# A change to a kernel

A Trainium2 kernel in raw Bass. Each change is traced through the code before it is run; then its result is given, and at the end why.

## The inputs

From the reference program:

~~~python
D_MODEL = 1024
BATCH = 1
SEQ = 256
DEPTH = 2
N_MEM = 256
EPS = 1e-6
Q_BLOCK = 128
FFN_DIM = 2816
A_HEADS = 4
A_Q_LORA = 384
A_KV_LORA = 256
A_NOPE = 128
A_ROPE = 64
A_V = 128
ROPE_BASE = 10000.0
B_HEADS = 4
B_HEAD_DIM = 128
B_WIDTH = B_HEADS * B_HEAD_DIM
B_CONV = 4
B_CHUNK = 128
C_HEADS = 8
C_Q_LORA = 384
C_KV_LORA = 256
C_NOPE = 128
C_V = 128
IDX_HEADS = 8
IDX_DIM = 64
TOPK_MAX = 256
X_HEADS = 4
X_HEAD_DIM = 128
AB_IN = A_Q_LORA + A_KV_LORA + A_ROPE + 3 * B_WIDTH
AB_SPLITS = (A_Q_LORA, A_Q_LORA + A_KV_LORA, A_Q_LORA + A_KV_LORA + A_ROPE,
             A_Q_LORA + A_KV_LORA + A_ROPE + B_WIDTH, A_Q_LORA + A_KV_LORA + A_ROPE + 2 * B_WIDTH)
AB_MIX = A_HEADS * A_V + B_WIDTH
C_IN = C_Q_LORA + C_KV_LORA + IDX_HEADS * IDX_DIM + IDX_DIM + IDX_HEADS
C_SPLITS = (C_Q_LORA, C_Q_LORA + C_KV_LORA, C_Q_LORA + C_KV_LORA + IDX_HEADS * IDX_DIM,
            C_Q_LORA + C_KV_LORA + IDX_HEADS * IDX_DIM + IDX_DIM)
N_EVEN = (DEPTH + 1) // 2
~~~

The reference program's inputs, by name, type and shape:

~~~text
x: float32 [1, 256, 1024]
mem: float32 [1, 256, 1024]
positions: int32 [1, 256]
norm_g: float32 [2, 8, 1024]
mem_norm_g: float32 [2, 1024]
ffn_w_gate: float32 [2, 2, 1024, 2816]
ffn_w_up: float32 [2, 2, 1024, 2816]
ffn_w_down: float32 [2, 2, 2816, 1024]
xa_wq: float32 [2, 1024, 512]
xa_wk: float32 [2, 1024, 512]
xa_wv: float32 [2, 1024, 512]
xa_wo: float32 [2, 512, 1024]
ab_w_in: float32 [1, 1024, 2240]
ab_w_out: float32 [1, 1024, 1024]
mla_cq_g: float32 [1, 384]
mla_ckv_g: float32 [1, 256]
mla_w_uq: float32 [1, 384, 768]
mla_w_ukv: float32 [1, 256, 1024]
ml_conv_w: float32 [1, 4, 512]
ml_conv_b: float32 [1, 512]
ml_wq: float32 [1, 4, 128, 128]
ml_wk: float32 [1, 4, 128, 128]
ml_w_gates: float32 [1, 1536, 8]
ml_b_gates: float32 [1, 8]
ml_gn_g: float32 [1, 512]
ml_skip: float32 [1, 512]
c_w_in: float32 [1, 1024, 1224]
c_w_out: float32 [1, 1024, 1024]
c_cq_g: float32 [1, 384]
c_ckv_g: float32 [1, 256]
c_w_uq: float32 [1, 384, 1024]
c_w_uk: float32 [1, 8, 256, 128]
c_w_uv: float32 [1, 8, 256, 128]
~~~

## The kernel

This version passes the check below. Parts that the changes do not touch are left out, as marked.

~~~python
import numpy as np
import concourse.bass as bass
from concourse import mybir
from contextlib import ExitStack
F32, F32R, I32 = mybir.dt.float32, mybir.dt.float32r, mybir.dt.int32
ALU, ACT, AX = mybir.AluOpType, mybir.ActivationFunctionType, mybir.AxisListType
P = 128
TOK, D, L = 256, 1024, 2
NT, KT = TOK // P, D // P
FF = 2816
PAIRS = FF // (2 * P)
EPS = 1e-6
# ... lines 13 to 30 left out
def weight_chunks(A):
# ... lines 32 to 36 left out
    def fill(s):
        if s in FILL:
            n, l, i = FILL[s][1], int(FILL[s][2]), int(FILL[s][4])
            add(FILL[s], A[f'xa_w{n}'][l, i])
# ... lines 41 to 68 left out
    add("og.0", cols(w, *AB_COLS[7][1:]))
    add("ua", cols(A['mla_w_uq'][0], 4 * HD, 4 * (HD + ROPE)),
        *(A[n][0].rearrange("h p n -> p h n") for n in ('ml_wq', 'ml_wk')), split=False)
    add("og.1", cols(w, *AB_COLS[8][1:]))
    rows("abo", A['ab_w_out'][0])
# ... lines 74 to 88 left out
AB_COLS = [("ab.0", 0, 256), ("ab.1", 256, 512), ("ab.2", 512, 704), ("xm.0", 704, 960), ("xm.1", 960, 1216),
           ("vm.0", 1216, 1472), ("vm.1", 1472, 1728), ("og.0", 1728, 1984), ("og.1", 1984, 2240)]
# ... lines 91 to 95 left out
UNITS += [("xa1", t, i) for t in range(NT) for i in range(2)]
FILL = {3: (0, 0), 4: (0, 1), 5: (1, 0), 6: (1, 1), 7: (2, 0)}
DSA_SPLITS = {1: "co.1", 3: "co.2", 5: "co.3"}
FILL = {1: "xk0.0", 2: "xk0.1", 3: "xk1.0", 4: "xk1.1", 6: "xv1.0"}
XA_FILL = [["xv0.0", "xv0.1"], ["xv1.1"]]
def key_tiles(u):
    kind, t, _ = UNITS[u]
    return NT if kind[:2] == "xa" else t + 1
def units_of(key):
    return [u for u, unit in enumerate(UNITS) if unit[0] == key]
def bank_uses():
    out = []
    def fill(s):
        if s in FILL:
            out.append(FILL[s])
    def ffn(s):
        fill(s)
        out.extend(f"{w}{s}.{p}{j}" for p in range(PAIRS) for w in "GU" for j in "ab")
    def names(text):
        out.extend(text.split())
    def cross(l, s):
        u = units_of(f"xa{l}")
        fill(s)
        xv = XA_FILL[l]
        out.extend([f"xq{l}.0", f"xq{l}.1", f"score{u[0]}", f"score{u[1]}"] +
                   [f"score{u[2]}", xv[0], f"pT{u[0]}"] +
                   xv[1:] + [f"pT{u[1]}", f"score{u[3]}", f"pv{u[0]}", f"pv{u[1]}",
                    f"pT{u[2]}", f"pT{u[3]}", f"pv{u[2]}", f"pv{u[3]}"])
    ffn(0)
    out.insert(out.index(f"G0.{PAIRS - 1}a"), "mrow")
# ... lines 126 to 132 stand in the diff
    ffn(4)
    fill(5)
    names("c.0 c.1 c.2 qi.0 kiT qi.1")
    out.extend(SPARSE.format(*units_of("dsa")).split())
    cross(1, 6)
    ffn(7)
    return out
RELEVANCE = [(0, 0), (0, 1), (1, 0), (1, 1), (0, 2), (0, 3), (1, 2), (1, 3)]
SPARSE = """
    rel0.0 rel0.1 rel1.0 rel1.1 ccqT.0 ccqT.1 cckvT rel0.2 rel0.3 cuq.0.0 rel1.2 rel1.3 cuk.0 cuq.0.1
    score{0} cuk.1 cuv.0.0 score{1} cuq.1.0 pT{0} cuk.2 cuv.1.0 pv{0} score{2} pT{1} cuq.1.1 cuk.3 pv{1} cuv.0.1
    score{3} pT{2} cuv.1.1 pv{2} score{4} pT{3} pv{3} score{5} pT{4} score{6} pv{4} pT{5} score{7} pv{5} pT{6}
    pv{6} pT{7} pv{7}"""
NORMS = ["pre0", "m", "post0", "pre1", "cq", "ckv", "post1", "pre2", "post2", "pre3", "post3", "pre4", "post4",
         "pre5", "ccq", "cckv", "post5", "pre6", "post6", "pre7", "post7"]
NORM_WIDTH = {"cq": QL, "ccq": QL, "ckv": KVL, "cckv": KVL}
FFNS = {0: 0, 3: 1, 4: 2, 7: 3}
RAW_INPUT = (0, 2, 3, 4, 5, 6, 7)
CROSSES = (2, 6)
LAST_USE = {"ua": "mk.1", "uqn": "uqn.1", "ukv": "v.1", "ca": "cuq.1.1", "cb": "cuv.1.1"}
UNSPLIT = ("ua", "ca", "cb")
IN_STAGE = {"xm.0": 1, "xv0.1": 2, "xv1.1": 6}
PAIRED = {"vm.0": "vm.1", "xv0.0": "xv0.1"}
RESIDENT = {"uqr": ("ua", 0), "mwq": ("ua", 1), "mwk": ("ua", 2), "cuq.0": ("ca", 0), "cuq.1": ("ca", 1), "cuk_0": ("ca", 2), "cuk_1": ("cb", 0), "cuv_0": ("cb", 1),
            "cuv_1": ("cb", 2)}
def build(nc, A, out):
    ctx = ExitStack()
    with ctx:
        def sb(name, shape, dt=F32):
            return ctx.enter_context(nc.sbuf_tensor(name, shape, dt))
# ... lines 163 to 176 left out
        KTs = sb("KTs", [P, 8, TOK])
# ... lines 178 to 258 left out
        scT = vmT.rearrange("p h n -> p (h n)").rearrange("p (t h n) -> p t h n", t=NT, h=4)
        sq = flat(V[:, 1, :, :]).rearrange("p (g n) -> p g n", g=8)
        state = flat(mkT)[:, 0:520].rearrange("p (h n) -> p h n", h=4)
# ... lines 262 to 268 left out
        C = {c[0]: n for n, c in enumerate(chunks)}
# ... lines 270 to 287 left out
        split_hi = sem("split_hi")
        memory_hi_half = sem("memory_hi_half")
# ... lines 290 to 353 left out
        def full(name):
            n = T[name]
            return bank_full[n % BANKS], n // BANKS + 1
# ... lines 357 to 403 left out
        def used(c):
# ... lines 405 to 407 left out
            return full(name + "b" if name[0] in "GU" else PAIRED.get(name, LAST_USE.get(name, name)))
# ... lines 409 to 426 left out
        def query_scale(u):
            kind, t, _ = UNITS[u]
            n = norm_no[f"pre{CROSSES[int(kind[2])]}"]
            return rstd[:, n, t:t + 1]
        LAST = {s: C[f"D{s}.{PAIRS - 1}"] for s in FFNS}
        LAST.update({1: C["abo.3"], 2: C["xo0.1"], 5: C["co.3"], 6: C["xo1.1"]})
# ... lines 433 to 438 left out
        def _(sp):
# ... lines 440 to 451 left out
            def load(c, src=None, i=0):
                if slot_before[c]:
                    sp.wait_ge(split_lo, slot_before[c] + 3 * TURN * i)
                if chunks[c][0] in ("D3.0", "D7.0"):
                    sp.wait_ge(*full(f"score{units_of('xa0' if chunks[c][0] == 'D3.0' else 'xa1')[3]}"))
# ... lines 457 to 505 left out
            while c < len(chunks):
# ... lines 507 to 509 left out
                else:
# ... lines 511 to 513 left out
                    elif name != "cb":
# ... lines 515 to 526 left out
        def _(pool):
# ... lines 528 to 539 left out
            def rms(name, t):
# ... lines 541 to 543 left out
                f = 4.0 if post and sub in FFNS else float(HD) if name[:3] == "pre" and sub in CROSSES else 1.0
# ... lines 545 to 579 left out
            for s in range(SUBS):
# ... lines 581 to 584 left out
                elif s in FFNS:
                    pool.wait_ge(g_lo_done, FFNS[s] * PAIRS + 2)
                else:
                    pool.wait_ge(prob_done, units_of(f"xa{CROSSES.index(s)}")[0] + 1)
# ... lines 589 to 610 left out
        def _(pe):
# ... lines 612 to 643 left out
            def token_terms_by_part(c, o, t, gate=None):
                k_, n = size(c)
                pe.wait_ge(split_hi, n_split[c])
# ... lines 647 to 664 left out
            def first_features(name, s):
                c = C[name]
                pe.wait_ge(split_hi, n_split[c])
# ... lines 668 to 690 left out
            def first_gate(name, s):
                c = C[name]
                pe.wait_ge(split_hi, n_split[c])
# ... lines 694 to 750 left out
            def first_up(name):
# ... lines 752 to 754 left out
                pe.wait_ge(split_hi, n_split[c])
# ... lines 756 to 766 left out
            def gate_or_up(name, i=0):
# ... lines 768 to 770 left out
                pe.wait_ge(split_hi, n_split[c] + 3 * TURN * i)
# ... lines 772 to 783 left out
            def gate_and_up(gate, up, i=0):
                outs = []
                for name in (gate, up):
                    c = C[name]
                    hi = w_hi[:, c % RING, :].rearrange("p (k n) -> p k n", k=KT)
                    pe.wait_ge(split_hi, n_split[c] + 3 * TURN * i)
# ... lines 790 to 838 left out
            def fill(s, half, out_=None):
                if s not in FILL:
                    return
                name = FILL[s]
# ... lines 843 to 901 left out
            def down_by_part(c, a_hi, a_lo):
                k_, n = size(c)
                hi, lo = (w[:, c % RING, 0:k_ * n].rearrange("p (k n) -> p k n", k=k_) for w in (w_hi, w_lo))
                pe.wait_ge(split_hi, n_split[c])
# ... lines 906 to 926 left out
            def down_0_by_part(c, a_hi, a_lo, final):
                k_, n = size(c)
                hi, lo = (w[:, c % RING, 0:k_ * n].rearrange("p (k n) -> p k n", k=k_) for w in (w_hi, w_lo))
                pe.wait_ge(split_hi, n_split[c])
# ... lines 931 to 942 left out
            def last_downs_1(pair, s, first=False, ready=None):
                for half in range(2):
                    for n, (c, a_hi, a_lo) in enumerate(pair):
# ... lines 946 to 953 left out
                        elif final:
# ... lines 955 to 974 left out
            def ffn(s):
# ... lines 976 to 1001 left out
                if s == 0:
                    g0, u0 = C["G0.0"], C["U0.0"]
                    n = len(STEPS)
                    by_steps("G0.0", STEPS, [(first_h_lo, q + 1) for q in range(n)],
                             [(first_w_hi, q + 1) for q in range(n - 1)] + [(split_hi, n_split[g0])],
                             [(first_w_lo, q + 1) for q in range(n - 1)] + [(split_lo, n_split[g0])])
                    by_steps("U0.0", [(0, 4), (4, 8)], [None, None], [(up_hi, 1), (split_hi, n_split[u0])],
                             [(up_lo, 1), (split_lo, n_split[u0])])
                elif s == 7:
# ... lines 1011 to 1088 left out
            def cross(l, s):
                u0, u1, u2, u3 = units_of(f"xa{l}")
# ... lines 1091 to 1112 left out
                scores(u3)
# ... lines 1114 to 1120 left out
                def third_values():
                    prob_transposes(u3)
                    values(u2)
                last_downs_0(pair, True, ready=lambda: ready(f"pv{u1}"), between=third_values)
                values(u3)
                ready(f"pv{u2}")
                last_downs_1(pair, s, True, ready=lambda: ready(f"pv{u3}"))
# ... lines 1128 to 1204 left out
            out_ = take("gT")
            for k, f in enumerate(feats):
                q = 32 * (k % 4)
                last = nc.tensor.matmul(out_[q:q + 32, 0:TOK], w_gates[:, k, :], f, start=(k < 4), stop=(k >= 8))
            filled("gT", last)
            for name in ("uqn.0", "uqn.1", "kT.0", "kT.1", "rT.0", "rT.1"):
                ready(name)
            scores(0)
            scores(1)
            ready("gT")
            out_ = take("gates")
            for t in range(NT):
                last = nc.tensor.matmul(out_[:, 8 * t:8 * t + 8], gT[:, P * t:P * (t + 1)], gate_pick[:, 0:8],
                                        start=True, stop=True)
            filled("gates", last)
            feature_major("og.0", h_hi, h_lo)
            prob_transposes(0)
            prob_transposes(1)
            pe.wait_ge(lf_done, 1)
            lf = small[:, 2:4, 0:4]
            up("cum", [(slice(0, 4), [(upper[:, :], lf[:, 0, :])]), (slice(4, 8), [(upper[:, :], lf[:, 1, :])]),
                       (slice(8, 12), [(ones[:, :], lf[:, 0, :])])])
            scores(2)
            scores(3)
            pe.wait_ge(gate_rows, 1)
            for t in range(NT):
                transposes(f"arow.{t}", [small[:, 10 + t, h:h + 1].to_broadcast([P, P]) for h in range(4)])
            feature_major("og.1", h_hi, h_lo)
            ready("v.0")
# ... lines 1234 to 1248 stand in the diff
                ready(f"S.{t}")
                transposes(f"scT.{t}", [sc[:, t, h, :] for h in range(4)])
            ready("state.0")
            ready("state.1")
            for i in range(2):
                up(f"qc.{i}", [(slice(256 * j, 256 * j + HD + 2),
                                [(mqT[:, 2 * i + j, P:2 * P], state[:, 2 * i + j, :])]) for j in range(2)])
            def numerators(t):
                ready(f"scT.{t}")
                for i in range(2):
                    up(f"num{t}.{i}", [(slice(256 * j, 256 * j + HD + 2),
                                              [(scT[:, t, 2 * i + j, :], vaug[:, t, 2 * i + j, :])])
                                             for j in range(2)])
            numerators(0)
            numerators(1)
            ready("pv3")
            down_rows("abo", 0, True)
            rows = (h_hi[:, 2:4], h_lo[:, 2:4], False, False)
            down_tile(C["abo.1"], 0, *rows)
            for i in range(2):
                pe.wait_ge(hn_done, i + 1)
                transposes(f"hnT.{i}", [hh[:, 4 * t + 2 * i + j, :] for j in range(2) for t in range(NT)])
            down_tile(C["abo.1"], 1, *rows).then_inc(down_done, 1)
            pe.wait_ge(out_f, 1)
            (c0, *a0), (c1, *a1) = last_rows("abo", 4)
            down_tile(c0, 0, *a0, False, False)
            pe.wait_ge(out_f, 2)
            down_0_by_part(c1, *a1, True).then_inc(y0_full, 1)
            last_downs_1(last_rows("abo", 4), 1)
# ... lines 1278 to 1328 left out
            def output_rows(i, t):
# ... lines 1330 to 1337 left out
                elif i == 3:
# ... lines 1339 to 1391 left out
            ffn(7)
            assert next(order, None) is None
        @block.scalar
        def _(act):
            done = [0]
            nxt = [0]
            def link(ins):
                done[0] += 1
                ins.then_inc(act_chain, 1)
                act.wait_ge(act_chain, done[0])
            def hi_half(c, i=0):
                k, n = size(c)
                act.wait_ge(*landed(c, i))
                name = chunks[c][0]
                if not isinstance(i, int) and name[0] == "G":
                    act.wait_ge(down_done, n_down[c + 2] - 2 + TURN * i)
                elif c >= RING:
                    s, v = used(c - RING)
                    act.wait_ge(s, v + (0 if s is down_done else 4 * TURN // BANKS) * i)
                if name[:2] in ("xk", "xv"):
                    for j in range(KT):
                        o = slice(n * j, n * (j + 1))
                        ins = nc.scalar.activation(w_hi[:, c % RING, o], raw_at(c)[:, o], ACT.Copy,
                                                   scale=mem_gain(name, j))
                    ins.then_inc(split_hi, 1)
                    return
                nc.scalar.activation(w_hi[:, c % RING, 0:k * n], raw_at(c)[:, 0:k * n], ACT.Copy)\
                    .then_inc(split_hi, 1)
            def split_to(c):
                while nxt[0] <= min(c, len(chunks) - 1):
# ... lines 1422 to 1437 stand in the diff
                    .then_inc(freed[name][0], 1)
            def square(name, t, src, half=0, unread=junk):
                before = squares[name] - (2 if half == 0 and name[:4] == "post" else 1)
                if before:
                    act.wait_ge(square_done[t], before)
                n = norm_no[name]
                nc.scalar.activation(unread[:, t, 0:src.shape[-1]], src, ACT.Square, accum_out=ss[:, n, t, half:half + 1])\
                    .then_inc(square_done[t], 1)
            def input_hi(s, t, halves=(0, 1)):
                for k in [4 * half + j for half in halves for j in range(4)]:
                    if quarters(s, t) and k % 2 == 0:
                        act.wait_ge(turned[t], 2 * (s - 1) + pieces_before(s) + k // 2 + 1)
                    elif k % 4 == 0:
                        act.wait_ge(turned[t], 2 * (s - 1) + (pieces_before(s) if t else 0) + k // 4 + 1)
                    ins = nc.scalar.activation(h_hi[:, k, P * t:P * (t + 1)], turned_at(s, t, k), ACT.Copy,
                                               scale=gain(s, k))
                    if k % 4 == 3 or quarters(s, t) and k % 2:
                        ins.then_inc(h_hi_done, 1)
            def square_half(s, last, t, half):
                act.wait_ge(*output_rows(s, t, half))
                square(f"post{s}", t, y[:, t, 512 * half:512 * (half + 1)], half)
            def boundary(s, last):
                fill = s + 1 in FILL
                split_to(last + 1)
                if s not in CROSSES and s != 5:
                    square_half(s, last, 0, 0)
                    square_half(s, last, 0, 1)
                if s + 1 == SUBS:
                    square_half(s, last, 1, 0)
                    square_half(s, last, 1, 1)
                elif s + 1 not in RAW_INPUT:
# ... lines 1469 to 1471 left out
                    square_half(s, last, 1, 0)
                    square_half(s, last, 1, 1)
# ... lines 1474 to 1477 left out
                    if fill:
                        evacuate_memory(FILL[s + 1])
                    input_hi(s + 1, 1)
                else:
                    if fill or s == 6:
                        split_to(last + 2)
                    square_half(s, last, 1, 0)
                    if s == 3:
                        square_half(s, last, 1, 1)
                    input_hi(s + 1, 0, [0])
                    if s + 1 in MIXERS:
                        input_hi(s + 1, 0, [1])
                        square_half(s, last, 1, 1)
                        split_to(last + 2)
                    elif s == 6:
                        input_hi(s + 1, 0, [1])
                        square_half(s, last, 1, 1)
                    else:
                        if s != 3:
                            square_half(s, last, 1, 1)
# ... lines 1498 to 1505 left out
                    if fill:
                        evacuate_memory(FILL[s + 1])
# ... lines 1508 to 1586 left out
            def output_hi(u):
                kind, t, pair = UNITS[u]
                act.wait_ge(*full(f"pv{u}"))
                nc.scalar.activation(h_hi[:, 2 * pair:2 * pair + 2, P * t:P * (t + 1)],
                                     bank(f"pv{u}")[:, 0:2 * P].rearrange("p (h n) -> p h n", h=2), ACT.Copy)\
                    .then_inc(o_hi_done, 1)
            def evacuate_memory(name):
# ... lines 1594 to 1596 left out
                elif name[2] == "0":
                    assert C["xv0.0"] % RING < C["xv0.1"] % RING
                    evacuate(name, XV[:, i, :])
                else:
                    evacuate(name, XV[:, :, 256 * i:256 * (i + 1)], bank(name).rearrange("p (t n) -> p t n", t=NT))
            def cross(l, s):
                u0, u1, u2, u3 = units_of(f"xa{l}")
                xv = XA_FILL[l]
                split_to(C[xv[0]])
                evacuate(f"xq{l}.0", QT[:, 0:2, :].rearrange("p h n -> p (h n)"))
                split_to(C[xv[0]] + 1)
                evacuate(f"xq{l}.1", QT[:, 2:4, :].rearrange("p h n -> p (h n)"))
                exps(u0)
                exps(u1)
                split_to(C[xv[0]] + 2)
                if l:
                    prob_copy(u0)
                    exps(u2)
                    evacuate_memory(xv[0])
                    prob_copy(u1)
                else:
                    evacuate_memory(xv[0])
                    prob_copy(u0)
                    exps(u2)
                split_to(C[f"xo{l}.1"])
                for name in xv[1:]:
                    evacuate_memory(name)
                if not l:
                    prob_copy(u1)
                output_hi(u0)
                output_hi(u1)
                prob_copy(u2)
# ... lines 1629 to 1645 stand in the diff
                for k in range(k0, k1):
                    nc.scalar.activation(h_hi[:, k, :], first_x(n, k), ACT.Copy, scale=first_gain[:, k:k + 1])\
                        .then_inc(first_h_hi, 1)
                nc.scalar.activation(w_hi[:, 0, TOK * k0:TOK * k1], first_w(n), ACT.Copy)\
                    .then_inc(split_hi if k1 == KT else first_w_hi, 1)
            for half in range(2):
                act.wait_ge(*(landed(1) if half else (first_up_load, 16)))
                o = slice(CH // 2 * half, CH // 2 * (half + 1))
                nc.scalar.activation(w_hi[:, 1, o], raw_at(1)[:, o], ACT.Copy).then_inc(split_hi if half else up_hi, 1)
            nxt[0] = 2
            split_to(2)
            for t in range(NT):
                act.wait_ge(x_load[t], 16)
                square("pre0", t, x[:, t, :])
            split_to(3)
            ffn(0)
            for i, (name, c0, c1) in enumerate(AB_COLS[:3]):
                split_to(C[name] + 2)
                lo, hi = 256 * i, min(c1, QL + KVL)
                src = bank(name).rearrange("p (t n) -> p t n", t=NT)
                act.wait_ge(*full(name))
                if c1 > hi:
                    nc.scalar.activation(rin[:, :, 4, :], src[:, :, hi - c0:c1 - c0], ACT.Copy)
                nc.scalar.activation(lat[:, :, lo:hi], src[:, :, lo - c0:hi - c0], ACT.Copy)\
                    .then_inc(freed[name][0], 1)
                if i == 0:
                    act.wait_ge(sin_args, 1)
                    nc.scalar.activation(ang[:, 2:4].rearrange("p a t n -> p (a t n)"),
                                         ang[:, 0:2].rearrange("p a t n -> p (a t n)"), ACT.Sin).then_inc(sin_done, 1)
            act.wait_ge(*freed["ab.1"])
# ... lines 1676 to 1684 left out
            def mlstm_values(i):
                act.wait_ge(*full(f"vm.{i}"))
# ... lines 1687 to 1693 left out
            for name, k in (("cqT.0", 0), ("cqT.1", 2), ("ckvT", 3)):
                n = 1 if name == "cqT.1" else 2
                act.wait_ge(*full(name))
# ... lines 1697 to 1708 left out
            split_to(C["og.0"])
# ... lines 1710 to 1712 left out
            split_to(C["og.1"])
            for t in range(NT):
                evacuate(f"v.{t}", V[:, 0, t, :])
            for i in range(2):
                act.wait_ge(*full(f"uqr.{i}"))
# ... lines 1718 to 1726 left out
            evacuate("rT.0", qrT[:, :, :].rearrange("p h n -> p (h n)"))
            evacuate("rT.1", krT[:, :, :].rearrange("p h n -> p (h n)"))
            evacuate("ktok", ktok.rearrange("p h n -> p (h n)"))
            evacuate("gT", gT, bank("gT")[:, 0:TOK])
            split_to(C["abo.0"])
            exps(0)
            exps(1)
            act.wait_ge(gate_abs, 1)
            link(nc.scalar.activation(small[:, 4:6, 0:4], small[:, 4:6, 0:4], ACT.Exp, scale=-1.0))
            nc.scalar.activation(small[:, 6:8, 0:4], small[:, 4:6, 0:4], ACT.Ln, bias=1.0).then_inc(gate_exp, 1)
            def output_gate(i):
                evacuate(f"og.{i}", ogT[:, 2 * i:2 * i + 2, :].rearrange("p h n -> p (h n)"))
            output_gate(0)
            prob_copy(0)
            prob_copy(1)
            exps(2)
            exps(3)
            split_to(C["abo.1"])
            act.wait_ge(key_decay_in, 1)
            nc.scalar.activation(small[:, 23, 0:4], small[:, 21, 0:4], ACT.Exp).then_inc(key_decay_done, 1)
            for t in range(NT):
                act.wait_ge(dm_done, t + 1)
                nc.scalar.activation(Dm[:, t].rearrange("p h n -> p (h n)"), Dm[:, t].rearrange("p h n -> p (h n)"),
                                     ACT.Exp).then_inc(decay_done, 1)
                if t == 0:
                    output_gate(1)
                    output_hi(0)
                    output_hi(1)
                    prob_copy(2)
                    prob_copy(3)
# ... lines 1757 to 1770 stand in the diff
                    h = 2 * i + j
                    ins = nc.scalar.activation(qcs[:, h, :], bank(f"qc.{i}")[:, 256 * j:256 * j + HD + 2], ACT.Copy,
                                               scale=small[:, 18, 4 + h:5 + h])
                ins.then_inc(freed[f"qc.{i}"][0], 1)
            act.wait_ge(mean_done, 1)
            for g in range(8):
                ins = nc.scalar.activation(sq[:, g, :], nd[:, g // 4, g % 4, 0:HD], ACT.Square,
                                           bias=small[:, 21, g:g + 1], accum_out=small[:, 22, g:g + 1])
            ins.then_inc(dev_done, 1)
            act.wait_ge(*freed["og.1"])
            og = ogT[:, :, :].rearrange("p h n -> p (h n)")
            nc.scalar.activation(og, og, ACT.Sigmoid).then_inc(og_done, 1)
            split_to(C["abo.3"])
            for i in range(2):
                act.wait_ge(out_hi, i + 1)
                nc.scalar.activation(h_hi[:, 4 + 2 * i:6 + 2 * i, :], otmp[:, 2 * i:2 * i + 2, :], ACT.Copy)\
                    .then_inc(o_hi_done, 1)
            boundary(1, C["abo.3"])
            cross(0, 2)
            ffn(3)
            ffn(4)
            for i in range(2):
                split_to(C[f"c.{i}"] + 2)
                evacuate(f"c.{i}", lat[:, :, 256 * i:256 * (i + 1)],
                         bank(f"c.{i}").rearrange("p (t n) -> p t n", t=NT))
            split_to(C["c.2"] + 2)
            act.wait_ge(*freed["c.1"])
            act.wait_ge(*freed["c.2"])
            for name, a, b in (("ccq", 0, QL), ("cckv", QL, QL + KVL)):
# ... lines 1800 to 1816 left out
            for name, k in (("ccqT.0", 0), ("ccqT.1", 2), ("cckvT", 3)):
                n = 1 if name == "ccqT.1" else 2
                act.wait_ge(*full(name))
# ... lines 1820 to 1846 left out
            output_hi(us[0])
# ... lines 1848 to 1852 left out
            output_hi(us[1])
# ... lines 1854 to 1857 left out
            output_hi(us[2])
# ... lines 1859 to 1861 left out
            output_hi(us[3])
# ... lines 1863 to 1867 left out
            output_hi(us[4])
            output_hi(us[5])
            exps(us[7])
            prob_copy(us[6])
            square_half(5, C["co.3"], 0, 0)
            square_half(5, C["co.3"], 0, 1)
            output_hi(us[6])
            prob_copy(us[7])
            split_to(C["co.3"] + 1)
            output_hi(us[7])
# ... lines 1878 to 1880 left out
        def mlstm_and_mla(dve, link, split_to, lo_part, row_max, normalise, output_lo):
# ... lines 1882 to 1890 left out
            dve.wait_ge(*full("gates"))
# ... lines 1892 to 1904 left out
            split_to(C["abo.0"])
            dve.wait_ge(*full("cum"))
# ... lines 1907 to 1914 left out
            def state_scores(t):
                name = f"S.{t}"
                dve.wait_ge(decay_done, t + 1)
                dve.wait_ge(*full(name))
                nc.vector.scalar_tensor_tensor(sc[:, t], bank(name).rearrange("p (h n) -> p h n", h=4), HD ** -0.5,
                                               Dm[:, t], ALU.mult, ALU.mult).then_inc(freed[name][0], 1)
            tri = cmask[:, 0, 0:P].unsqueeze(1).to_broadcast([P, 4, P])
            for t in range(NT):
                name = f"arow.{t}"
                if t == 0:
                    dve.wait_ge(*full(name))
                    row = bank(name).rearrange("p (h n) -> p h n", h=4)
                    link(nc.vector.tensor_reduce(w0, row, AX.X, ALU.max))
                    nc.vector.tensor_tensor(Dm[:, t], row, tri, ALU.add).then_inc(freed[name][0], 1)
                else:
                    output_lo(0)
                    output_lo(1)
                    state_scores(0)
                dve.wait_ge(*freed[name])
                link(nc.vector.tensor_reduce(mj[:, t, :], Dm[:, t], AX.X, ALU.max))
                if t == 0:
                    link(nc.vector.tensor_scalar(w0, w0, 0.0, None, ALU.max))
                    nc.vector.tensor_tensor(sm[:, 21, 0:4], a_[:, 0, :], w0, ALU.subtract).then_inc(key_decay_in, 1)
                    link(nc.vector.tensor_tensor(mnew, btot, w0, ALU.add))
                    link(nc.vector.tensor_scalar(mj[:, 0, :], mj[:, 0, :], 0.0, None, ALU.max))
                else:
                    link(nc.vector.tensor_tensor(mj[:, 1, :], mj[:, 1, :], mnew, ALU.max))
                nc.vector.tensor_tensor(Dm[:, t], Dm[:, t], heads(mj[:, t, :]), ALU.subtract).then_inc(dm_done, 1)
                if t == 0:
                    dve.wait_ge(*full("arow.1"))
                    nc.vector.tensor_tensor(Dm[:, 1], bank("arow.1").rearrange("p (h n) -> p h n", h=4), tri, ALU.add)                        .then_inc(freed["arow.1"][0], 1)
                    normalise(2)
                    normalise(3)
                    dve.wait_ge(key_decay_done, 1)
                    dve.wait_ge(*freed["ktok"])
                    nc.vector.scalar_tensor_tensor(kw, ktok, HD ** -0.5, heads(sm[:, 23, 0:4]), ALU.mult, ALU.mult)\
                        .then_inc(kw_done, 1)
            ex = sm[:, 16:18, :]
            nc.vector.tensor_tensor(ex[:, 0, 4:8], mnew, mj[:, 1, :], ALU.subtract)
# ... lines 1954 to 1962 stand in the diff
                    dve.wait_ge(*full(name))
                    src = bank(name).rearrange("p (h n) -> p h n", h=2)[:, :, 0:HD + 2]
                    dst = nd[:, t, 2 * i:2 * i + 2, :]
                    if t == 0:
                        nc.vector.tensor_copy(dst, src).then_inc(freed[name][0], 1)
                    else:
                        dve.wait_ge(*freed[f"qc.{i}"])
                        nc.vector.tensor_tensor(dst, src, qcs[:, 2 * i:2 * i + 2, :], ALU.add)\
                            .then_inc(freed[name][0], 1)
                    dve.wait_ge(*freed[name])
            den = sm[:, 14, :]
            en = sm[:, 19, :]
            ndg = nd.rearrange("p t h n -> p (t h) n")
            dsum, nsum = (ndg[:, :, c:c + 1].rearrange("p g n -> p (g n)") for c in (HD, HD + 1))
            def groups(a):
                return a.unsqueeze(2).to_broadcast([P, 8, HD])
            mean = sm[:, 21, :]
            nc.vector.tensor_scalar(mean, nsum, -1.0 / HD, None, ALU.mult).then_inc(mean_done, 1)
            link(nc.vector.scalar_tensor_tensor(den, dsum, -1.0, dsum, ALU.mult, ALU.max))
            link(nc.vector.tensor_tensor(den, den, en, ALU.max))
            link(nc.vector.reciprocal(den, den))
            link(nc.vector.tensor_tensor(sm[:, 23, :], den, den, ALU.mult))
            dve.wait_ge(mean_done, 1)
            link(nc.vector.tensor_tensor(hh, ndg[:, :, 0:HD], groups(mean), ALU.add))
            lo_part(C["abo.2"], 0)
            dve.wait_ge(dev_done, 1)
            link(nc.vector.scalar_tensor_tensor(sm[:, 22, :], sm[:, 22, :], 1.0 / HD, sm[:, 23, :], ALU.mult, ALU.mult))
            nc.vector.tensor_scalar(sm[:, 20, :], sm[:, 22, :], EPS, None, ALU.add).then_inc(var_done, 1)
            lo_part(C["abo.2"], 1)
# ... lines 1992 to 2003 left out
            def normed(i, heads_of=(0, 1)):
                name = f"hnT.{i}"
                dve.wait_ge(*full(name))
# ... lines 2007 to 2025 left out
            split_to(C["abo.3"])
        output_counts = [0]
        @block.vector
        def _(dve):
# ... lines 2030 to 2035 left out
            def lo_half(c, i=0, j0=0, j1=None):
                k, n = size(c)
                dve.wait_ge(*((memory_hi_half, 1) if j1 else (split_hi, n_split[c] + 3 * TURN * i)))
                name = chunks[c][0]
                if name[:2] in ("xk", "xv"):
                    for j in range(j0, KT if j1 is None else j1):
# ... lines 2042 to 2045 left out
                    if j1 is None:
# ... lines 2047 to 2050 left out
            def split_to(c):
                while nxt[0] <= min(c, len(chunks) - 1):
                    if chunks[nxt[0]][2]:
                        lo_half(nxt[0])
                    nxt[0] += 1
            def lo_part(c, half):
                o = slice(CH // 2 * half, CH // 2 * (half + 1))
                dve.wait_ge(split_hi, n_split[c])
# ... lines 2059 to 2067 left out
            def input_lo(s, t, halves=(0, 1)):
                for k in [4 * half + j for half in halves for j in range(4)]:
                    if quarters(s, t) and k % 2 == 0:
                        dve.wait_ge(h_hi_done, 4 * (s - 1) + pieces_before(s) + 2 + k // 2 + 1)
                    elif k % 4 == 0:
                        dve.wait_ge(h_hi_done, 4 * (s - 1) + pieces_before(s) + 2 * t + k // 4 + 1)
                    o = (slice(None), k, slice(P * t, P * (t + 1)))
                    ins = nc.vector.scalar_tensor_tensor(h_lo[o], turned_at(s, t, k), gain(s, k),
                                                         h_hi[o].bitcast(F32), ALU.mult, ALU.subtract)
                    if k % 2:
                        ins.then_inc(input_done[t], 1)
            def input_rows(s, t):
                scale_rows(f"pre{s}", t, x[:, t, :], xn[:, t, :]).then_inc(xn_done[t], 1)
            def gained(s, t, halves=(0, 1)):
                for half in halves:
                    o = slice(512 * half, 512 * (half + 1))
                    dve.wait_ge(square_done[t], squares[f"post{s}"] - 1 + half)
                    dve.wait_ge(gain_full, 16 * (s + 1))
                    nc.vector.tensor_tensor(stage[:, t, o], y[:, t, o], gain_row[:, o], ALU.mult)\
                        .then_inc(stage_done, 1)
            def residual(s, t):
                n = norm_no[f"post{s}"]
                dve.wait_ge(stage_done, 2 * (NT * s + t + 1))
                dve.wait_ge(rstd_done[t], n + 1)
                for half in range(2):
                    o = slice(512 * half, 512 * (half + 1))
                    nc.vector.scalar_tensor_tensor(x[:, t, o], stage[:, t, o], rstd[:, n, t:t + 1], x[:, t, o],
                                                   ALU.mult, ALU.add).then_inc(x_done[t] if half else x_half[t], 1)
                dve.wait_ge(x_done[t], s + 1)
            def boundary(s, last):
                fill = s + 1 in FILL
# ... lines 2099 to 2105 stand in the diff
                    residual(s, 1)
                elif s + 1 not in RAW_INPUT:
                    lo_part(last + 1 + fill, 0)
                    input_rows(s + 1, 0)
                    gained(s, 1)
                    residual(s, 1)
                    input_lo(s + 1, 0)
                    lo_part(last + 1 + fill, 1)
                    input_rows(s + 1, 1)
                    split_to(last + 2 + fill)
                    input_lo(s + 1, 1)
                elif s != 4:
                    if s == 1:
                        split_to(last + 2)
                    gained(s, 1, [0])
                    if s in (2, 5):
                        split_to(last + 2)
                    if s == 6:
                        input_lo(s + 1, 0)
                    gained(s, 1, [1])
                    residual(s, 1)
                    for half in range(2):
                        for t in (1,) if s == 6 else range(NT):
                            input_lo(s + 1, t, [half])
                        if s == 3 and half == 0:
                            split_to(last + 2)
                    split_to(last + 2 + fill)
                else:
                    gained(s, 1, [0])
                    input_lo(s + 1, 0, [0])
                    if s + 1 in MIXERS:
                        input_lo(s + 1, 0, [1])
                    gained(s, 1, [1])
                    residual(s, 1)
# ... lines 2140 to 2145 left out
            def ffn(s):
                c0, base = C[f"G{s}.0"], FFNS[s] * PAIRS
                def sums(w, p, dst, i=0):
                    for j in range(2):
                        name = f"{w}{s}.{p}{'ab'[j]}"
                        dve.wait_ge(*later(full(name), 4 * TURN // BANKS, i))
# ... lines 2152 to 2172 left out
                def last_by_halves(p):
                    for j, (gu_sem, hi_sem, lo_sem) in enumerate(((gu_half, g_hi_half, g_lo_half),
                                                                  (gu_done, g_hi_done, g_lo_done))):
                        name, o = f"U{s}.{p}{'ab'[j]}", slice(TOK * j, TOK * (j + 1))
                        dve.wait_ge(*full(name))
# ... lines 2178 to 2247 left out
            def row_max(u):
                kind, t, pair = UNITS[u]
                name = f"score{u}"
                dve.wait_ge(*full(name))
                b = bank(name).rearrange("p (h n) -> p h n", h=2)
                if kind[:2] == "xa":
                    link(nc.vector.tensor_reduce(einv[:, u, :], b, AX.X, ALU.max))
                    dve.wait_ge(rstd_done[t], norm_no[f"pre{CROSSES[int(kind[2])]}"] + 1)
# ... lines 2256 to 2274 left out
                w = P * key_tiles(u)
                nc.vector.tensor_tensor(p_sb[:, u % 2, :, 0:w], p_sb[:, u % 2, :, 0:w],
                                        einv[:, u, :].unsqueeze(2).to_broadcast([P, 2, w]), ALU.mult)\
                    .then_inc(prob_done, 1)
            def output_lo(u):
                kind, t, pair = UNITS[u]
                output_counts[0] += 1
                dve.wait_ge(o_hi_done, output_counts[0])
                o = (slice(None), slice(2 * pair, 2 * pair + 2), slice(P * t, P * (t + 1)))
                nc.vector.tensor_tensor(h_lo[o], bank(f"pv{u}")[:, 0:2 * P].rearrange("p (h n) -> p h n", h=2),
                                        h_hi[o].bitcast(F32), ALU.subtract).then_inc(freed[f"pv{u}"][0], 1)
            def cross(l, s):
                u0, u1, u2, u3 = units_of(f"xa{l}")
                split_to(C[XA_FILL[l][0]])
                split_to(C[XA_FILL[l][0]] + 1)
                row_max(u0)
                row_max(u1)
                normalise(u0)
                normalise(u1)
                if l:
                    row_max(u2)
                split_to(C[XA_FILL[l][0]] + 2)
                if not l:
                    row_max(u2)
                normalise(u2)
                split_to(C[f"xo{l}.1"])
                output_lo(u0)
                output_lo(u1)
                row_max(u3)
                normalise(u3)
# ... lines 2305 to 2318 stand in the diff
                    dve.wait_ge(first_h_hi, k + 1)
                    ins = nc.vector.scalar_tensor_tensor(h_lo[:, k, :], first_x(n, k), first_gain[:, k:k + 1],
                                                         h_hi[:, k, :].bitcast(F32), ALU.mult, ALU.subtract)
                ins.then_inc(first_h_lo, 1)
                dve.wait_ge(*((split_hi, n_split[0]) if k1 == KT else (first_w_hi, n + 1)))
                o = slice(TOK * k0, TOK * k1)
                nc.vector.tensor_tensor(w_lo[:, 0, o], first_w(n), w_hi[:, 0, o].bitcast(F32), ALU.subtract)\
                    .then_inc(split_lo if k1 == KT else first_w_lo, 1)
            def up_low(half):
                dve.wait_ge(*((split_hi, n_split[1]) if half else (up_hi, 1)))
                o = slice(CH // 2 * half, CH // 2 * (half + 1))
                nc.vector.tensor_tensor(w_lo[:, 1, o], raw_at(1)[:, o], w_hi[:, 1, o].bitcast(F32), ALU.subtract)\
                    .then_inc(split_lo if half else up_lo, 1)
            up_low(0)
            for j in range(2):
                name = f"G0.0{'ab'[j]}"
                dve.wait_ge(*full(name))
                nc.vector.tensor_reduce(gs[:, 0, TOK * j:TOK * (j + 1)], bank(name).rearrange("p (a n) -> p n a", a=2),
                                        AX.X, ALU.add).then_inc(sum_done, 1)
            up_low(1)
            nxt[0] = 2
            ffn(0)
            split_to(C["ab.0"] + 2)
            dve.wait_ge(pos_load, 16)
            dve.wait_ge(const_done, 2)
            link(nc.vector.tensor_reduce(gate_pick[:, :], ident[:, :].rearrange("p (j n) -> p n j", j=4), AX.X, ALU.add))
            link(nc.vector.tensor_copy(pos[:, :], pos_i[:, :]))
            for t in range(NT):
                ins = nc.vector.tensor_scalar(ang[:, 0, t, :], inv_freq[:, :], pos[:, t:t + 1], None, ALU.mult)
            link(ins)
# ... lines 2349 to 2397 left out
            split_to(C["og.0"])
            split_to(C["og.1"])
# ... lines 2400 to 2412 left out
            boundary(1, C["abo.3"])
# ... lines 2414 to 2418 left out
            dve.wait_ge(*full("c.2"))
# ... lines 2420 to 2493 left out
            gained(5, 0)
            residual(5, 0)
# ... lines 2496 to 2502 left out
def laid_out(name, a):
    if name in ('ffn_w_gate', 'ffn_w_up'):
        a = a.reshape(L, 2, KT, P, PAIRS, 2 * P).transpose(0, 1, 4, 3, 2, 5)
    elif name == 'ffn_w_down':
        a = a.reshape(L, 2, PAIRS, 2, P, D).transpose(0, 1, 2, 4, 3, 5)
    elif name in ('xa_wq', 'xa_wk', 'xa_wv'):
        a = a.reshape(L, KT, P, 2, 2 * P).transpose(0, 3, 2, 1, 4)
    elif name == 'mla_w_uq':
# ... lines 2511 to 2541 left out
~~~

## The check

Each version is built for the chip and then run in the instruction-level simulator with its race detector on. The run must end, and the outputs must be finite and agree with the reference within bounds. A version can fail by a data race, a semaphore race, a deadlock, NaN or inf, wrong values, a read of memory that it has not written, or a refusal by the build. The simulator fills memory that was never written with NaN and refuses most reads of bytes that still belong to an earlier tile.

## Change 1, to the kernel above

~~~diff
--- before.py
+++ after.py
@@ -126,7 +126,7 @@
     fill(1)
     names("ab.0 ab.1 ab.2 xm.0 xm.1 vm.0 cqT.0 cqT.1 ckvT vm.1 uqn.0 uqn.1 kT.0 kT.1 v.0 v.1 uqr.0 uqr.1 "
           "mq.0 mq.1 mk.0 mk.1 vmT.0 vmT.1 rT.0 rT.1 ktok gT score0 score1 gates og.0 pT0 pT1 cum "
-          "score2 score3 arow.0 arow.1 og.1 pv0 pv1 S.0 S.1 pT2 pT3 state.0 state.1 pv2 pv3 scT.0 scT.1 qc.0 qc.1 "
+          "score2 score3 arow.0 arow.1 og.1 pv0 pv1 S.0 pT2 pT3 state.0 state.1 S.1 pv2 pv3 scT.0 scT.1 qc.0 qc.1 "
           "num0.0 num0.1 num1.0 num1.1 hnT.0 hnT.1")
     cross(0, 2)
     ffn(3)
@@ -1234,15 +1234,17 @@
             ready("v.1")
             values(0)
             values(1)
-            for t in range(NT):
+            def state_scores(t):
                 up(f"S.{t}", [(slice(P * h, P * (h + 1)), [(tile(mqT[:, h, :], t), tile(mkT[:, h, :], t))])
                               for h in range(4)])
+            state_scores(0)
             prob_transposes(2)
             prob_transposes(3)
             pe.wait_ge(kw_done, 1)
             for i in range(2):
                 up(f"state.{i}", [(slice(256 * j, 256 * j + HD + 2),
                                    [(kw[:, 2 * i + j, :], vaug[:, 0, 2 * i + j, :])]) for j in range(2)])
+            state_scores(1)
             values(2)
             values(3)
             for t in range(NT):
@@ -1422,16 +1424,19 @@
                     if chunks[nxt[0]][2]:
                         hi_half(nxt[0])
                     nxt[0] += 1
-            def memory_hi(c, half):
+            def memory_hi(c, j0, j1):
                 k, n = size(c)
-                if half == 0:
+                if j0 == 0:
                     act.wait_ge(*landed(c))
                     act.wait_ge(*used(c - RING))
-                for j in range(4 * half, 4 * half + 4):
+                for j in range(j0, j1):
                     o = slice(n * j, n * (j + 1))
                     ins = nc.scalar.activation(w_hi[:, c % RING, o], raw_at(c)[:, o], ACT.Copy,
                                                scale=mem_gain(chunks[c][0], j))
-                ins.then_inc(split_hi if half else memory_hi_half, 1)
+                    if j == 3:
+                        ins.then_inc(memory_hi_half, 1)
+                    elif j == KT - 1:
+                        ins.then_inc(split_hi, 1)
             def evacuate(name, dst, src=None, func=ACT.Copy, scale=1.0):
                 act.wait_ge(*full(name))
                 nc.scalar.activation(dst, bank(name) if src is None else src, func, scale=scale)\
@@ -1629,17 +1634,19 @@
                 exps(u3)
                 last = C[f"xo{l}.1"]
                 if s + 1 in FILL:
-                    memory_hi(last + 1, 0)
+                    memory_hi(last + 1, 0, 4)
+                else:
+                    split_to(last + 1)
                 prob_copy(u3)
                 output_hi(u2)
                 if s + 1 in FILL:
-                    memory_hi(last + 1, 1)
+                    memory_hi(last + 1, 4, 6)
+                square_half(s, last, 0, 0)
+                output_hi(u3)
+                square_half(s, last, 0, 1)
+                if s + 1 in FILL:
+                    memory_hi(last + 1, 6, 8)
                     nxt[0] = last + 2
-                else:
-                    split_to(last + 1)
-                output_hi(u3)
-                square_half(s, last, 0, 0)
-                square_half(s, last, 0, 1)
                 boundary(s, last)
             for n, (k0, k1) in enumerate(STEPS):
                 act.wait_ge(first_load[n], 16)
@@ -1757,14 +1764,15 @@
             act.wait_ge(ex_in, 1)
             nc.scalar.activation(small[:, 18:20, :].rearrange("p a n -> p (a n)")[:, 4:16],
                                  small[:, 16:18, :].rearrange("p a n -> p (a n)")[:, 4:16], ACT.Exp).then_inc(ex_done, 1)
+            act.wait_ge(*full("S.1"))
             for i in range(2):
                 evacuate(f"state.{i}", state[:, 2 * i:2 * i + 2, :],
                          bank(f"state.{i}").rearrange("p (h n) -> p h n", h=2)[:, :, 0:HD + 2])
-            split_to(C["abo.2"])
             output_hi(2)
             output_hi(3)
             for t in range(NT):
                 evacuate(f"scT.{t}", scT[:, t].rearrange("p h n -> p (h n)"))
+            split_to(C["abo.2"])
             for i in range(2):
                 act.wait_ge(*full(f"qc.{i}"))
                 for j in range(2):
@@ -1954,9 +1962,9 @@
             link(nc.vector.tensor_tensor(ex[:, 1, :].rearrange("p (t n) -> p t n", t=NT), bc, mj, ALU.add))
             nc.vector.tensor_scalar(ex[:, 1, :], ex[:, 1, :], -1.0, None, ALU.mult).then_inc(ex_in, 1)
             state_scores(1)
-            split_to(C["abo.1"])
             output_lo(2)
             output_lo(3)
+            split_to(C["abo.1"])
             for t in range(NT):
                 for i in range(2):
                     name = f"num{t}.{i}"
@@ -2099,7 +2107,7 @@
                 split_to(last + 1)
                 if s not in CROSSES and s != 5:
                     gained(s, 0)
-                if s != 5:
+                if s not in CROSSES and s != 5:
                     residual(s, 0)
                 if s + 1 == SUBS:
                     gained(s, 1)
@@ -2305,14 +2313,15 @@
                 c = C[f"xo{l}.1"] + 1
                 if s + 1 in FILL:
                     lo_half(c, j1=4)
+                else:
+                    split_to(c)
                 output_lo(u2)
                 output_lo(u3)
+                gained(s, 0)
+                residual(s, 0)
                 if s + 1 in FILL:
                     lo_half(c, j0=4)
                     nxt[0] = c + 1
-                else:
-                    split_to(c)
-                gained(s, 0)
                 boundary(s, C[f"xo{l}.1"])
             for n, (k0, k1) in enumerate(STEPS):
                 for k in range(k0, k1):
~~~

### Trace

1. Hunks in order.
 - Bank list: "S.1" moves behind state.1, so PSUM bank numbers shift for pT2, pT3, state.0 and state.1.
 - PE: S.0 is issued first; S.1 goes after state.1 and before values(2).
 - `memory_hi(c, j0, j1)`: w_hi pieces, `memory_hi_half` at j == 3, `split_hi` at j == 7.
 - ACT cross: pieces 0-4, 4-6, 6-8 with post squares between; the s = 6 `split_to` moves ahead of `prob_copy(u3)`.
 - ACT mLSTM: a new wait on `full("S.1")` before the state evacuations; `split_to(C["abo.2"])` moves behind scT.
 - DVE mLSTM: `split_to(C["abo.1"])` moves behind output_lo(2), (3).
 - DVE boundary: residual(s, 0) is skipped for crosses.
 - DVE cross: split, gained and residual are reordered.

2. Does the list agree with PE issue order? PE issues S.0, pT2, pT3, state.0, state.1, S.1, pv2, pv3. The list reads "S.0 pT2 pT3 state.0 state.1 S.1 pv2 pv3 scT.0 scT.1". They agree, and the total count is unchanged, so later names keep their numbers.

3. Does the bank reuse deadlock? BANKS is not printed. y appears to hold four PSUM banks, so take BANKS = 4 and number from score2 = 0: arow.0 2, arow.1 3, og.1 4, pv0 5, pv1 6, S.0 7, pT2 8, pT3 9, state.0 10, state.1 11, S.1 12, pv2 13, pv3 14, scT.0 15.
 - pT2 needs og.1: `output_gate(1)` follows dm_done 1 on ACT and precedes prob_copy(2).
 - pT3 needs pv0 and state.0 needs pv1: DVE's output_lo(0), (1) open its t = 1 trip and wait only for output_hi(0), (1).
 - state.1 needs S.0: state_scores(0) waits for decay_done 1 and S.0.
 - S.1 needs pT2: prob_copy(2). pv2 needs pT3: prob_copy(3).
 - pv3 needs state.0: ACT evacuates it after ex_in and full S.1. PE issues S.1 before values(3), and DVE's ex_in precedes its own state_scores(1).
 - scT.0 needs state.1, scT.1 needs S.1, qc.0 needs pv2 and qc.1 needs pv3; all are served by ACT or DVE work already reached.
 With BANKS = 8 the predecessors are score2, score3, arow.0, arow.1 and og.1, all freed earlier. No cycle either way.

4. Does evacuating state overwrite what S.1 reads? `state = flat(mkT)[:, 0:520]`, and S.1 reads `tile(mkT[:, h, :], 1)`. Formerly S.1 preceded state on PE. Now full("state.0") would not cover S.1. The new `act.wait_ge(*full("S.1"))` sits before both evacuations. The Trainium skill's PSUM page says matmuls start and complete in program order, so the last S.1 matmul's increment also covers S.0. The hazard is real and this line closes it. Can another increment meet that wait? The next user of S.1's bank needs S.1 freed by DVE, and the counts are monotone.

5. What else could now run before S.1 finishes? state_scores(0) writes sc[:, 0] after full S.0; formerly too it was not ordered behind S.1. kw and DVE's writes of Dm are in the same position. prob_copy(2) formerly followed S.1 through full pT2. Its destination is left out, but qc still reads mqT after that copy and nothing printed makes it alias mkT.

6. Moved abo splits. ACT's abo.2 split waits for its load and for an older chunk in w_hi. Could abo.2's load hang on DVE's abo.1 low half? That follows output_lo(3), which needs output_hi(2), (3); both now precede the ACT split. scT needs S.1 freed, before output_lo. DVE's num loop waits for freed qc only after its own split. PE's down_rows come after numerators, as before. No cycle.

7. `memory_hi` by hand for s = 2 (3 in FILL, xk1.0): (0, 4) waits once and increments memory_hi_half at j = 3; (4, 6) does j = 4, 5 with no increment; (6, 8) increments split_hi at j = 7. So each semaphore gets one increment, as before. The Trainium skill's PSUM page calls the ScalarE queue strict FIFO, so j = 7 closes the earlier pieces. DVE reads j 0-3 after memory_hi_half and 4-7 after split_hi. `nxt[0] = last + 2` remains, and no other chunk's split falls between.

8. Squares earlier, s = 2: is y tile 0 complete without output_hi(u3)? `square_half` waits on `output_rows(s, t, half)`. PE runs `last_downs_0(...)` with third_values inside, then values(u3). It needs prob_copy(u3) only after third_values, and ACT has issued that before the square. Tile 0 needs pv u0 and u1, freed earlier. So the wait can be met. The body of `output_rows` on ACT is left out; the ordinary boundary relies on it directly too, without a pv wait in front.

9. DVE at s = 2: lo_half(j1=4), output_lo(u2), output_lo(u3), gained, residual, lo_half(j0=4). output_lo(u3) needs ACT's output_hi(u3), after only the first square. gained needs square_done[0] for both halves, issued before memory_hi(6, 8). residual(2, 0) waits for stage_done 2*(4+0+1) = 10, reached by gained, and rstd_done from Pool, which follows the squares. None needs the second low half. ACT's last pieces need nothing from DVE. PE's fill of xk1.0 follows and waits.

10. Is residual run once? Boundary now excludes CROSSES (2, 6) and 5; the cross calls it for 2 and 6, and s = 5 has its own at `residual(5, 0)`. x_done[0] still rises once per sublayer.

11. s = 6: 7 is not in FILL, so ACT's `split_to(last + 1)` takes G7.0 before prob_copy(u3). If used(c - RING) were xo1.0 this would hang. At s = 2 the earlier version waits on used(c - RING) for the same position, last + 1, before prob_copy(u3), and completes; there c - 2 is xo0.0, so RING exceeds 2. The older chunks, xv1.1 back, are consumed before exps(u3). The raw slot needs at most DVE's split of xo1.1, done before output_lo(u0). DVE's split_to(c) waits on that ACT split, and output_lo follows. The D7.0 wait on the score concerns a later load. No cycle.

12. Weighing: the riskiest access is the state evacuation over mkT, closed by the full("S.1") wait; second is the early G7.0 split, closed by ring distance. Left-out lines leave small doubt about SP order and `output_rows`. The forecast is that the version passes.

Verdict before the run: it passes the check (chance of passing: 87 in 100).

### Result

The version passed the check. It also gave the right result on a Trainium2 chip.

## Why change 1 passed

A near version failed with a data race:

~~~text
RaceCondition: Single-core race (core 0)
WRITE(KTs) without proper synchronization with prior op READ(KTs) which is PE instruction #1624, but this WRITE is only synchronized with PE instructions through #1621.
Prior Instruction I-2520 :  PE Matmult wait:S[bank_read1]>=12 out=[dt.float32@psum_set+2560:[[4096, 128], [1, 128]]] in=[dt.float32@KTs_set+1152:[[2048, 128], [1, 128]], dt.float32@QT_set+1152:[[2048, 128], [1, 128]]] start_tensor_calc=True stop_tensor_calc=True tile_size=(128, 128) tile_position=(0, 0) 
[cut]
~~~

From that version to this one:

~~~diff
--- before.py
+++ after.py
@@ -1765,4 +1765,5 @@
             nc.scalar.activation(small[:, 18:20, :].rearrange("p a n -> p (a n)")[:, 4:16],
                                  small[:, 16:18, :].rearrange("p a n -> p (a n)")[:, 4:16], ACT.Exp).then_inc(ex_done, 1)
+            act.wait_ge(*full("S.1"))
             for i in range(2):
                 evacuate(f"state.{i}", state[:, 2 * i:2 * i + 2, :],
~~~

The place most likely to break is the storage that `state` shares with the keys: `state = flat(mkT)[:, 0:520]`, while S.1 still reads `tile(mkT[:, h, :], t)` with t = 1. Before the change PE issued S.1 ahead of the state matmuls, so the wait of `evacuate("state.0", ...)` on its full bank also covered S.1. Now S.1 follows state.1, and neither state wait covers it. The added `act.wait_ge(*full("S.1"))` stands before both evacuations.

The near version lacks only that line and stopped on a WRITE(KTs) against a READ(KTs). The prior read is a matmul at KTs_set+1152 and QT_set+1152: with 256 tokens per head that is index 4, token 128, which fits head 0 of S.1 with `mkT` in the second half of KTs (that view is not printed). The first evacuation writes 260 elements, 1024 to 1283 under that reading, over 1152 to 1279.

The write is likely state.0's evacuation: synchronized through #1621, then two state.1 matmuls, then S.1's first at #1624.

The rule comes from the code and the message: a write over a matmul's operand must be synchronized with that matmul or a later one, here by a wait. The PSUM page's in-order completion of matmuls lets the wait on S.1's last matmul cover the earlier ones.

The trace in hindsight. The forecast was right. Step 4 decided it: it named the overlay, the lost cover of full("state.0") and the line that restores it, and the near version's message confirms that hazard. Step 3 assumed BANKS = 4; the message fits this, since bank_read1 goes with psum_set+2560, bank 5, if four banks come first for y. Steps 5, 8 and 11 rested partly on left-out lines: the destination of prob_copy, `output_rows`, and the ring distance. The pass shows no race or hang there in the simulator, and the chip run gave the right result.

To carry over. When a matmul is moved behind another whose completion wait used to cover it, look for buffers overlaid on its operands and check that each overwrite now follows a wait on the moved matmul or a later one.
